# A change to a kernel

A Trainium2 kernel in raw Bass. Each change is traced through the code before it is run; then its result is given, and at the end why.

## The inputs

From the reference program:

~~~python
D_MODEL = 1024
BATCH = 1
SEQ = 256
DEPTH = 2
GRID_W = 64
CTX_LEN = 256
HEAD_DIM = 64
ROPE_THETA = 10000.0
NORM_EPS = 1e-6
Q_BLOCK = 128
NEG_INF = -1e30
ADA_CHUNKS = 6
NA_HEADS = 8
NA_WIN_H = 8
NA_WIN_W = 16
DIFF_HEADS = 4
DIFF_V_DIM = 2 * HEAD_DIM
GQA_Q_HEADS = 8
GQA_KV_HEADS = 2
GQA_GROUP = GQA_Q_HEADS // GQA_KV_HEADS
MLA_HEADS = 8
MLA_NOPE = 64
MLA_ROPE = 32
MLA_QK = MLA_NOPE + MLA_ROPE
MLA_V = 64
MLA_Q_RANK = 256
MLA_KV_RANK = 128
D_FF = 2816
N_EXPERTS = 8
TOP_K = 2
D_FF_EXPERT = 3584
MOE_BLOCK = 128
N_EVEN = (DEPTH + 1) // 2
N_ODD = DEPTH // 2
EVEN_COLS = (NA_HEADS * HEAD_DIM, NA_HEADS * HEAD_DIM, NA_HEADS * HEAD_DIM,
             DIFF_HEADS * 2 * HEAD_DIM, DIFF_HEADS * 2 * HEAD_DIM, DIFF_HEADS * DIFF_V_DIM)
ODD_COLS = (GQA_Q_HEADS * HEAD_DIM, GQA_KV_HEADS * HEAD_DIM, GQA_KV_HEADS * HEAD_DIM,
            MLA_Q_RANK, MLA_KV_RANK, MLA_ROPE)
EVEN_IN = sum(EVEN_COLS)
ODD_IN = sum(ODD_COLS)
~~~

The reference program's inputs, by name, type and shape:

~~~text
x: float32 [1, 256, 1024]
c: float32 [1, 1024]
ctx: float32 [1, 256, 1024]
c_ctx: float32 [1024]
ada_w: float32 [2, 1024, 6144]
ada_b: float32 [2, 6144]
norm1_g: float32 [2, 1024]
norm2_g: float32 [2, 1024]
ev_w_in: float32 [1, 1024, 3072]
ev_w_out: float32 [1, 1024, 1024]
na_q_g: float32 [1, 64]
na_k_g: float32 [1, 64]
na_rpb: float32 [1, 8, 15, 31]
diff_q_g: float32 [1, 64]
diff_k_g: float32 [1, 64]
diff_lq1: float32 [1, 64]
diff_lk1: float32 [1, 64]
diff_lq2: float32 [1, 64]
diff_lk2: float32 [1, 64]
diff_subln_g: float32 [1, 128]
ffn_w_gate: float32 [1, 1024, 2816]
ffn_w_up: float32 [1, 1024, 2816]
ffn_w_down: float32 [1, 2816, 1024]
od_w_in: float32 [1, 1024, 1184]
od_w_out: float32 [1, 1024, 1024]
gqa_q_g: float32 [1, 64]
gqa_k_g: float32 [1, 64]
mla_cq_g: float32 [1, 256]
mla_w_uq: float32 [1, 256, 768]
mla_ckv_g: float32 [1, 128]
mla_w_ukv: float32 [1, 128, 1024]
mla_q_g: float32 [1, 96]
mla_k_g: float32 [1, 96]
moe_router: float32 [1, 1024, 8]
moe_w1: float32 [1, 8, 1024, 3584]
moe_w3: float32 [1, 8, 1024, 3584]
moe_w2: float32 [1, 8, 3584, 1024]
~~~

## The kernel

This version passes the check below. Parts that the changes do not touch are left out, as marked.

~~~python
import math
from contextlib import ExitStack
import numpy as np
import concourse.bass as bass
from concourse import mybir
F32 = mybir.dt.float32
F32R = mybir.dt.float32r
I32 = mybir.dt.int32
ALU = mybir.AluOpType
ACT = mybir.ActivationFunctionType
AX = mybir.AxisListType
P = 128
D = 1024
KT = D // P
S_LAT = 256
S_ALL = 512
GRID_W = 64
# ... lines 18 to 27 left out
NE = 8
# ... lines 29 to 31 left out
CAP = 128
ROUNDS = -(-S_LAT // CAP)
LAM_INIT = 0.8 - 0.6 * math.exp(-0.3 * 0)
RING = 4
SLOT = 4096
# ... lines 37 to 63 left out
def rope_table(dim, tile):
    pos = np.arange(tile * P, tile * P + P)
# ... lines 66 to 74 left out
def shape_constants():
# ... lines 76 to 85 left out
    col = np.arange(GRID_W)
# ... lines 87 to 91 left out
class Chain:
    def __init__(self, eng, sem, reg=None, per=0):
        self.eng, self.sem, self.reg, self.per, self.n = eng, sem, reg, per, 0
    def after(self, ins):
        ins.then_inc(self.sem, 1)
        self.n += 1
        self.eng.wait_ge(self.sem, self.n if self.reg is None else self.reg * self.per + self.n)
def build_kernel(nc, a, out):
    with ExitStack() as ctx:
        def sb(name, shape, dt=F32):
            return ctx.enter_context(nc.sbuf_tensor(name, shape, dt))
        def sem(name):
            return ctx.enter_context(nc.semaphore(name))
        xT = sb("xT", [P, KT, S_ALL])
# ... lines 106 to 112 left out
        ada = sb("ada", [P, 2, 48, 2])
# ... lines 114 to 125 left out
        ring012 = sb("ring", [P, RING - 1, SLOT])
# ... lines 127 to 130 left out
        etab = sb("etab", [P, 3 * FU])
        with ExitStack() as early:
            ring3 = early.enter_context(nc.sbuf_tensor("ring3", [P, SLOT], F32))
            work = early.enter_context(nc.sbuf_tensor("work", [P, 16384], F32))
            hT = early.enter_context(nc.sbuf_tensor("hT", [P, KT, S_ALL], F32))
            scr = early.enter_context(nc.sbuf_tensor("scr", [P, 11, 512], F32))
        with ExitStack() as dense:
            dense.enter_context(nc.sbuf_tensor("ring3_kept", [P, SLOT], F32))
# ... lines 139 to 142 left out
            dense.enter_context(nc.sbuf_tensor("scr_kept", [P, 6, 512], F32))
            fsb = dense.enter_context(nc.sbuf_tensor("fsb", [P, FU], F32R))
        assert 16384 == (KT + 2 * HALF_T[0]) * S_ALL
        whi = sb("whi", [P, URING, UNIT], F32R)
        wlo = sb("wlo", [P, URING, UNIT], F32R)
# ... lines 148 to 158 stand in the diff
            return cst[:, o + lo:o + (w if hi is None else hi)]
        def vv(name):
            o, w = VEC_AT[name]
            return vec[:, o:o + w]
        ident = cv("ident")
        def rope_of(dim, tile):
            o = tile * 2 * dim
            n = "rope64" if dim == 64 else "rope32"
            return cv(n, o, o + dim), cv(n, o + dim, o + 2 * dim)
        def area(o, *dims):
            n = int(np.prod(dims))
            v = work[:, o:o + n]
# ... lines 171 to 179 left out
        QcT = area(0, 4, S_LAT)
        KcT = area(1024, 2, S_ALL)
        QdT = area(2048, 8, S_LAT)
# ... lines 183 to 185 left out
        cqT = area(10752, 2, S_LAT)
# ... lines 187 to 189 left out
        htok = btf[:, 0:2 * D].rearrange("p (a b) -> p a b", b=D)
        NI = ROUNDS * NE + 1
        def tail(o, *dims):
            n = int(np.prod(dims))
            v = btf[:, 2 * D + o:2 * D + o + n]
            if len(dims) == 2:
# ... lines 196 to 205 stand in the diff
        tn = [scr[:, 6 + i, :] for i in range(3)]
        acc = scr[:, 2:6, :]
# ... lines 208 to 218 left out
        for j in range(FT // 2):
            order += [("F0", j), ("A1", j)]
# ... lines 221 to 258 left out
        for nm in ("n00", "n01", "n10", "n11"):
# ... lines 260 to 262 left out
        for nm in ("L0", "L1", "UQ"):
            proj[nm] = {k: sem(f"proj{nm}_{k}") for k in
                        ("done", "squared", "reduced", "root", "taken", "normed", "rotated", "turned", "stored")}
        att = {}
        for nm in ("A0", "A1"):
            att[nm] = {k: sem(f"att{nm}_{k}") for k in
                       ("score", "max", "exp", "inverse", "scaled", "mixed", "turned", "copied", "pv", "out",
                        "osq", "ored", "oroot")}
        outp = {}
        for nm in ("O0", "O1"):
# ... lines 273 to 282 left out
        tok_rd = sem("expert_tokens_ready")
        rt_mm = sem("router_logits_done")
        rt_sel = sem("router_choice_ready")
        rt_ein = sem("router_exp_in")
# ... lines 287 to 300 stand in the diff
        m_silu = sem("expert_silu_ready")
        m_mul = sem("expert_hidden_ready")
        m_t = sem("expert_hidden_turned")
        m_hh = sem("expert_hidden_high_ready")
# ... lines 305 to 312 stand in the diff
                return 4 * j + (16 if j >= 6 else 0)
            return 24 + 4 * j + (20 if j >= 4 else 0)
        unit_src = []
        gate_at, up_at, down_at = {}, {}, {}
        for nm, js in (("F0", range(0, 6)), ("D0", range(0, 4)), ("F0", range(6, 11)), ("D0", range(4, 8))):
            for j in js:
                assert first_unit(nm, j) == len(unit_src)
                for q in range(2):
                    for z in range(2):
                        cs = slice(q * P, (q + 1) * P)
                        if nm == "F0":
# ... lines 324 to 349 left out
        for nm in ("O0", "O1"):
# ... lines 351 to 385 left out
        for c, t in [(0, 0), (0, 1)] + [(1, t) for t in range(4)] + [(2, t) for t in range(4)]:
# ... lines 387 to 400 left out
            elif c == 1:
# ... lines 402 to 409 left out
                if t < 2:
                    cq = tb[:, 256:512].unsqueeze(1)
                    un["groups"].append(dict(src=ps[b][:, 256:512].unsqueeze(1), sq=(256, 512), nh=1, hd=256,
                                             dst=cq, gain=vv("mla_cq_g"), outs=[cq], rope=None))
# ... lines 414 to 474 left out
        def att_plan(layer):
# ... lines 476 to 511 left out
            pairs = groups = banks = mixes = scales = 0
            for jb in jobs:
                jb["pair"], jb["group"], jb["banks0"] = pairs, groups, banks
                if jb["kind"] == "head":
# ... lines 516 to 518 left out
                banks += 2 if jb["kind"] == "head" else 1
                if jb["kind"] != "sub":
                    pairs += 1
                groups += jb["last"]
                jb["banks"], jb["mixes"], jb["scales"] = banks, mixes, scales
            by_pair = [jb for jb in jobs if jb["kind"] != "sub"]
            squares = sum(1 for jb in by_pair if jb["last"] and jb["kind"] == "diff")
            return dict(jobs=jobs, pairs=by_pair, squares=squares, outs=groups - squares, banks=banks)
        plans = {"A0": att_plan(0), "A1": att_plan(1)}
        LAG_TURN, LAG_PV = 2, 3
        NSTEP = {nm: len(pl["jobs"]) + LAG_PV + 1 for nm, pl in plans.items()}
        ROOT_STEP = 20
        def job_at(pl, i):
# ... lines 532 to 537 stand in the diff
            def load(g, dst, src, wait=True):
                if g >= RING and wait:
                    sp.wait_ge(*released[g - RING])
                sp.dma_start(dst, src).then_inc(slot_full[slot_of(g)], 16)
            def cols(w, c0, n):
                return w[:, c0:c0 + n].rearrange("(k p) n -> p k n", p=P)
            sp.dma_start(cond[:, :], a["cond"]).then_inc(s_cond, 16)
            sp.dma_start(xT[:, :, 0:S_LAT], a["xT"].rearrange("(k p) n -> p k n", p=P)).then_inc(s_x, 16)
            sp.dma_start(xT[:, :, S_LAT:S_ALL], a["ctxT"].rearrange("(k p) n -> p k n", p=P)).then_inc(s_x, 16)
# ... lines 547 to 553 stand in the diff
                    w, c0 = square[nm]
                    load(g, slot3(g, 512), cols(w, c0 + 512 * j, 512))
                elif nm == "F0":
                    load(g, slot3(g, 256)[:, 0:KT, :], cols(a["ffn_w_gate"], 256 * j, 256))
                    load(g, slot3(g, 256)[:, KT:2 * KT, :], cols(a["ffn_w_up"], 256 * j, 256), wait=False)
                elif nm == "D0":
                    r0 = (j // 4) * HALF_T[0] * P
                    rows = slice(r0, r0 + HALF_T[j // 4] * P)
# ... lines 562 to 568 left out
            def expert_chunk(e, c):
# ... lines 570 to 572 left out
                return m.rearrange("p (a b) -> p a b", b=D), w2[e, c - 14]
            def expert_load(e, c, sem_, value):
# ... lines 575 to 594 stand in the diff
            pool.memset(ones[:, :], 1.0).then_inc(s_ones, 1)
            rp = a["rpb"]
            pool.wait_ge(slot_full[3], 16)
            for rr in range(2):
                for h in range(8):
                    off = (h * RPB_DR + 1 - rr) * RPB_ROW + GRID_W - 1
                    pool.dma_start(bt[rr * 64:rr * 64 + 64, h, :, :],
                                   bass.AP(rp.tensor, off, [[2 * GRID_W - 2, 64], [RPB_ROW, 6], [1, 64]])).then_inc(s_bt, 16)
            pool.wait_ge(gain_rd, 1)
            def rotate(nm):
                s = proj[nm]
                for un in units[nm]:
# ... lines 607 to 612 left out
                    for gr in un["groups"]:
# ... lines 614 to 619 left out
                                ch.after(pool.tensor_tensor(o, gr["dst"], gb, ALU.mult))
# ... lines 621 to 623 left out
                            ch.after(pool.tensor_tensor(gr["dst"], gr["dst"], gb, ALU.mult))
# ... lines 625 to 632 left out
                        for c in range(2):
                            for ax in range(2):
                                ins = pool.tensor_tensor(b4[:, :, ax, c, :], x4[:, :, ax, 1 - c, :],
                                                         s4[:, ax, c, :].unsqueeze(1).to_broadcast([P, nh, q]), ALU.mult)
                        ch.after(ins)
                        for o in gr["outs"]:
                            ch.after(pool.tensor_tensor(o[:, :, r0:r0 + rl], va, vb, ALU.add))
                    pool.sem_inc(s["rotated"], 1)
            def att_pool(nm):
                s, pl = att[nm], plans[nm]
                for jb in pl["jobs"]:
                    if jb["kind"] != "head":
# ... lines 645 to 647 left out
                    for e in range(2):
                        c = (2 * i + e) % 64
                        pr = prob[2 * (i % 3) + e][:, 0:jb["nk"]]
# ... lines 651 to 663 stand in the diff
            act.dma_start(adab[:, :, :].rearrange("p a b -> p (a b)"), a["adab"]).then_inc(s_cst, 16)
            act.dma_start(ng[:, :, :, :].rearrange("p a b c -> p (a b c)"), a["ng"]).then_inc(s_cst, 16)
# ... lines 666 to 670 left out
            def root(nm, nt, summed=1):
                s = norm[nm]
                act.wait_ge(s["summed"], summed)
                act.activation(rt[:, 0:nt], ps[6][:, 0:nt], ACT.Sqrt, bias=eps[:, 0:1], scale=1.0 / D)\
                   .then_inc(s["root"], 1)
            def shift(nm, l, w, nt):
                s = norm[nm]
                n = 0
                for c in range(nt // S_LAT):
                    for k in range(KT):
                        n += 1
                        act.wait_ge(s["scaled"], n)
                        hv = hT[:, k, c * S_LAT:(c + 1) * S_LAT]
                        act.activation(hv, hv, ACT.Identity, bias=ada[:, l, 24 * w + k, c:c + 1])\
                           .then_inc(s["ready"], 1)
            def proj_act(nm):
# ... lines 687 to 706 left out
                def store(un):
                    v = un["v"]
                    act.wait_ge(s["turned"], v + 1)
                    bank = ps[4 + v % 2]
                    dst, rows = un["store"]
# ... lines 712 to 724 left out
            def att_act(nm):
                s, pl = att[nm], plans[nm]
                tiles = 0
                for i in range(NSTEP[nm]):
# ... lines 729 to 733 left out
                    if is_pair(jb):
                        n = jb["pair"]
                        for e in range(2):
                            c = (2 * n + e) % 64
                            act.wait_ge(s["max"], 2 * n + e + 1)
                            if n >= 3 and e == 0:
                                act.wait_ge(s["turned"], pl["pairs"][n - 3]["banks"])
# ... lines 741 to 744 left out
                    if jb is not None and jb["last"]:
# ... lines 746 to 753 left out
                        else:
                            act.activation(hT[:, 4 * jb["half"]:4 * jb["half"] + 4, t * P:(t + 1) * P],
                                           bank[:, :].rearrange("p (a b) -> p a b", b=P), ACT.Copy).then_inc(s["out"], 1)
                    jb = job_at(pl, i - LAG_TURN)
                    if jb is not None:
                        for e in range(2 if jb["kind"] == "head" else 1):
                            act.wait_ge(s["turned"], jb["banks0"] + e + 1)
# ... lines 761 to 771 left out
            for k in range(KT):
                if k >= 4:
                    act.wait_ge(norm["n00"]["summed"], k - 3)
                act.activation(sq[k % 4], xT[:, k, :], ACT.Square).then_inc(norm["n00"]["square"], 1)
            act.wait_ge(eps_set, 1)
            root("n00", S_ALL, KT)
            for j in range(4):
# ... lines 779 to 781 left out
                act.activation(adar[0:2, j % 2, :], ps[j % 2][0:2, :], ACT.Copy).then_inc(ada_row, 1)
# ... lines 783 to 788 left out
            def unit_high(u):
# ... lines 790 to 794 left out
                act.activation(unit_parts(u)[0], w, ACT.Copy).then_inc(f_hi, 1)
# ... lines 796 to 804 left out
            for u in range(UF, NUF + UF + 1):
                if u - UF - 1 in up_at:
                    f = up_at[u - UF - 1]
                    act.wait_ge(mul_rd, 2 + f + 1)
                    act.activation(hidh[:, kept(f), :], hbuf[f % 2], ACT.Copy).then_inc(f_hh, 1)
# ... lines 810 to 822 left out
            root("n11", S_LAT)
            shift("n11", 1, 1, S_LAT)
            for t in range(2):
                for hh in range(2):
                    act.wait_ge(tok_t, 2 * t + hh + 1)
                    act.activation(htok[:, t, hh * 512:(hh + 1) * 512], ps[2 * t + hh][:, :], ACT.Copy).then_inc(tok_rd, 1)
            act.wait_ge(rt_ein, 1)
# ... lines 830 to 836 stand in the diff
                    act.activation(xgr[:, 0, 4 * hh:4 * hh + 4, :], v3(ps[4 + hh][:, :], CAP), ACT.Copy)\
# ... lines 838 to 843 stand in the diff
                for h in range(NU):
                    if h == 3:
# ... lines 846 to 851 left out
                    if h % 4 == 2 and 0 <= j < 7:
                        act.wait_ge(m_t, n * 7 + (j + 1))
                        act.activation(hidr[:, 0, QF * j:QF * j + QF, :], v3(ps[2 + j % 2][:, :], CAP), ACT.Copy)\
# ... lines 855 to 859 left out
                        act.wait_ge(mslot_full[c % MRING], n * 112 + 16 * (c // MRING + 1))
                    act.wait_ge(m_pe, n * NU + (h + 1))
# ... lines 862 to 867 stand in the diff
            dve.memset(eps[:, :], EPS).then_inc(eps_set, 1)
            dve.wait_ge(s_cst, 80)
            for n in ("na_q_g", "diff_q_g", "gqa_q_g"):
                dve.tensor_scalar(vv(n), vv(n), HD ** -0.5, None, ALU.mult)
            dve.tensor_scalar(vv("mla_q_g"), vv("mla_q_g"), float(MLA_QK) ** -0.5, None, ALU.mult)
            dve.tensor_scalar(vv("diff_subln_g"), vv("diff_subln_g"), 1.0 - LAM_INIT, None, ALU.mult).then_inc(gain_rd, 1)
            dots = tn[2]
            ch.after(dve.tensor_tensor(dots[:, 0:64], vv("diff_lq1"), vv("diff_lk1"), ALU.mult))
            ch.after(dve.tensor_tensor(dots[:, 64:128], vv("diff_lq2"), vv("diff_lk2"), ALU.mult))
            dve.tensor_reduce(lamt[:, 0:2], v3(dots[:, 0:128], 64), AX.X, ALU.add).then_inc(lam_in, 1)
            def lam_dve():
                dve.wait_ge(lam_ex, 1)
                ch.after(dve.tensor_tensor(lamt[:, 4:5], lamt[:, 3:4], lamt[:, 2:3], ALU.subtract))
                ch.after(dve.tensor_scalar(lamt[:, 5:6], lamt[:, 4:5], -LAM_INIT, None, ALU.add))
            def bias_dve():
                dve.wait_ge(s_bt, 16 * 16)
                btv = bt[:, :, :, :].rearrange("p h u c -> p (h u) c")
                ch.after(dve.tensor_tensor(btv, btv, cv("mask").unsqueeze(1).to_broadcast([P, 48, GRID_W]), ALU.add))
            adam = ada[:, :, :, :].rearrange("p l m c -> p (l m) c")
            adabm = adab[:, :, :].rearrange("p l m -> p (l m)")
            def acc_step(g, par, nq, k, q, base):
# ... lines 889 to 892 left out
                col = scond[:, 2 * k + q:2 * k + q + 1]
# ... lines 894 to 902 left out
            def acc_take(n, m, nq):
                dve.wait_ge(sum_rd, n + 1)
                ms = slice(m, m + 4)
                dve.tensor_tensor(adam[:, ms, 0:nq], ps[6 + n % 2][:, 0:8].rearrange("p (m c) -> p m c", c=2)[:, :, 0:nq],
                                  adabm[:, ms].unsqueeze(2).to_broadcast([P, 4, nq]), ALU.add).then_inc(take_rd, 1)
# ... lines 908 to 914 left out
            def norm_dve(nm, l, w, nt):
# ... lines 916 to 918 left out
                for c in range(nt // S_LAT):
                    for k in range(KT):
                        tc = slice(c * S_LAT, (c + 1) * S_LAT)
                        dve.scalar_tensor_tensor(out=hT[:, k, tc], in0=xT[:, k, tc], scalar=amod[:, l, w, k, c:c + 1],
                                                 in1=rstd[:, tc], op0=ALU.mult, op1=ALU.mult).then_inc(s["scaled"], 1)
            def proj_dve(nm, between=lambda x: None):
# ... lines 925 to 947 left out
                def second(un):
# ... lines 949 to 952 left out
                    if v >= 3:
                        dve.wait_ge(s["turned"], v - 2)
                    o = 0
                    for gr in un["groups"]:
                        ins = dve.tensor_tensor(gr["dst"], gr["src"],
                                                rs8[:, v % 4, o:o + gr["nh"]].unsqueeze(2)
                                                .to_broadcast([P, gr["nh"], gr["hd"]]), ALU.mult)
# ... lines 960 to 962 left out
                            ins = dve.tensor_tensor(gr["dst"], gr["dst"],
                                                    gr["gain"].unsqueeze(1).to_broadcast([P, gr["nh"], gr["hd"]]), ALU.mult)
                    ins.then_inc(s["normed" if un.get("assembled") else "taken"], 1)
                pend = None
                for x, un in enumerate(us):
                    ahead = pend is not None and bool(pend.get("assembled"))
# ... lines 969 to 981 left out
            def att_dve(nm):
                s, pl = att[nm], plans[nm]
                for i in range(NSTEP[nm] + 1):
# ... lines 985 to 997 left out
                    if is_pair(jb):
# ... lines 999 to 1004 left out
                        else:
# ... lines 1006 to 1010 left out
                            dve.scalar_tensor_tensor(out=p1, in0=p1, scalar=rsum[:, c + 1:c + 2], in1=p0,
                                                     op0=ALU.mult, op1=ALU.add).then_inc(s["mixed"], 1)
                    elif jb is not None:
# ... lines 1014 to 1017 left out
                        dve.tensor_tensor(o3, o3, vv("diff_subln_g").unsqueeze(1).to_broadcast([P, 4, P]),
                                          ALU.mult).then_inc(s["mixed"], 1)
                    jb = job_at(pl, i - LAG_PV - 1)
                    if jb is not None and jb["last"] and jb["kind"] == "diff":
# ... lines 1022 to 1024 left out
                        dve.tensor_reduce(ssf[:, 4 * t:4 * t + 4], v3(osq, P), AX.X, ALU.add).then_inc(s["ored"], 1)
# ... lines 1026 to 1053 left out
            dve.tensor_tensor(adam[:, 0:16, :], ps[7][:, 0:32].rearrange("p (m c) -> p m c", c=2),
                              adabm[:, 0:16].unsqueeze(2).to_broadcast([P, 16, 2]), ALU.add).then_inc(ada_rd, 1)
# ... lines 1056 to 1095 left out
            dve.sem_inc(mul_rd, 2)
# ... lines 1097 to 1117 left out
            for u in range(UF, NUF + UF + 1):
                if u - UF - 1 in up_at:
# ... lines 1120 to 1124 left out
                    dve.tensor_tensor(hbuf[f % 2], sq[f % 2], ps[2 * (f % 2) + 1][:, :], ALU.mult).then_inc(mul_rd, 1)
# ... lines 1126 to 1157 left out
            def R(i):
                return ro[:, i, :, :]
            def B(ap):
                return ap.unsqueeze(2).to_broadcast([P, 2, NE])
            col = [ro[:, 16 + i, 0, 0:2] for i in range(8)]
            rank = cv("rank").unsqueeze(1).to_broadcast([P, 2, NE])
            dve.wait_ge(rt_mm, 1)
            ch.after(dve.tensor_copy(R(0), ps[5][:, 0:2 * NE].rearrange("p (t e) -> p t e", e=NE)))
            def best(src, eq, one, m):
                ch.after(dve.tensor_reduce(m, src, AX.X, ALU.max))
                ch.after(dve.tensor_tensor(eq, src, B(m), ALU.is_equal))
                ch.after(dve.tensor_tensor(eq, eq, rank, ALU.mult))
                ch.after(dve.tensor_reduce(col[7], eq, AX.X, ALU.max))
                ch.after(dve.tensor_tensor(one, eq, B(col[7]), ALU.is_equal))
            best(R(0), R(1), R(2), col[0])
            ch.after(dve.scalar_tensor_tensor(out=R(3), in0=R(2), scalar=-3e38, in1=R(0), op0=ALU.mult, op1=ALU.add))
            best(R(3), R(1), R(4), col[1])
            dve.tensor_tensor(R(5), R(2), R(4), ALU.add).then_inc(rt_sel, 1)
            dve.tensor_tensor(ro[:, 7, 0, 0:2], col[1], col[0], ALU.subtract).then_inc(rt_ein, 1)
            dve.wait_ge(rt_ex, 1)
# ... lines 1178 to 1215 stand in the diff
                    dve.tensor_tensor(xgr[:, 1, 4 * hh:4 * hh + 4, :], v3(ps[4 + hh][:, :], CAP),
# ... lines 1217 to 1240 stand in the diff
                        dve.tensor_tensor(hidtok[:, j % 2, :], sg[:, j % 2, :], ps[5 + 2 * (j % 2)][:, :], ALU.mult)\
                           .then_inc(m_mul, 1)
                    j = (h - 10) // 4
                    if h % 4 == 2 and 0 <= j < 7:
                        dve.wait_ge(m_hh, n * 7 + (j + 1))
# ... lines 1246 to 1266 stand in the diff
                pe.wait_ge(slot_full[slot_of(g)], 16 * loads_upto(g))
            def norm_pe(nm, nt, total):
                s = norm[nm]
                pe.wait_ge(s["square"], 1)
                pe.matmul(ps[6][:, 0:nt], ones[:, :], total[:, 0:nt], start=True, stop=True).then_inc(s["summed"], 1)
            def ada_first():
                def turn(j):
                    pe.wait_ge(ada_row, j + 1)
                    for q in range(4):
                        c = 2 * (4 * j + q)
                        ins = pe.transpose(ps[7][:, c:c + 2], adar[0:2, j % 2, q * P:(q + 1) * P], ident[0:2, 0:2])
# ... lines 1278 to 1292 left out
            def ada_sum(n, par, nq, i=None):
                pe.wait_ge(acc_rd, n + 1 if i is None else i * 2 + (n + 1))
# ... lines 1295 to 1300 left out
            def proj_pe(nm, between=lambda x: None):
                s, us = proj[nm], units[nm]
                def turn(un):
# ... lines 1304 to 1310 left out
                    ins.then_inc(s["turned"], 1)
# ... lines 1312 to 1327 left out
            def att_pe(nm):
                s, pl = att[nm], plans[nm]
                for i in range(NSTEP[nm]):
# ... lines 1331 to 1339 left out
                    if is_pair(jb):
                        n, g = jb["pair"], jb["group"]
                        bank = ps[6 + g % 2]
                        pe.wait_ge(s["copied"], jb["banks"])
# ... lines 1344 to 1361 left out
                    if jb is not None:
                        pe.wait_ge(s["copied"], jb["banks0"])
                        for e in range(2 if jb["kind"] == "head" else 1):
# ... lines 1365 to 1375 left out
                            ins.then_inc(s["turned"], 1)
            def out_pe(nm, an, nt):
                s = outp[nm]
                pe.wait_ge(att[an]["out"], plans[an]["outs"])
                pe.wait_ge(att[an]["copied"], plans[an]["banks"])
# ... lines 1381 to 1413 left out
            def gate_up(c, nq, i=None):
                for q in range(2):
                    f = 2 * c + q
                    pe.wait_ge(mul_rd, f + 1 if i is None else i * 4 + (f + 1))
                    for z in range(2):
                        u = first_unit("F0", c) + 2 * q + z
                        pe.wait_ge(f_lo, u + 1 if i is None else i * 8 + (u + 1))
# ... lines 1421 to 1468 left out
            for t in range(2):
                for k in range(KT):
                    pe.matmul(ps[5][:, t * NE:(t + 1) * NE], hT[:, k, t * P:(t + 1) * P], rtr[:, k, :],
                              start=(k == 0), stop=(k == KT - 1)) if not (t == 1 and k == KT - 1) else \
                        pe.matmul(ps[5][:, t * NE:(t + 1) * NE], hT[:, k, t * P:(t + 1) * P], rtr[:, k, :],
                                  start=False, stop=True).then_inc(rt_mm, 1)
            for t in range(2):
                for hh in range(2):
                    for q in range(4):
                        ins = pe.transpose(ps[2 * t + hh][:, q * P:(q + 1) * P],
                                           hT[:, 4 * hh + q, t * P:(t + 1) * P], ident)
                    ins.then_inc(tok_t, 1)
            pe.wait_ge(rt_sel, 1)
            up = cv("upper")
            ch0, ch1 = ro[:, 5, 0, :], ro[:, 5, 1, :]
            pe.matmul(ps[4][:, 0:NE], up, ch0, start=True, stop=True)
            pe.matmul(ps[4][:, NE:2 * NE], ones[:, :], ch0, start=True, stop=False)
            pe.matmul(ps[4][:, NE:2 * NE], up, ch1, start=False, stop=True)
            pe.matmul(ps[4][:, 2 * NE:3 * NE], ones[:, :], ch0, start=True, stop=False)
            pe.matmul(ps[4][:, 2 * NE:3 * NE], ones[:, :], ch1, start=False, stop=True).then_inc(rt_pos, 1)
            pe.wait_ge(tok_rd, 4)
# ... lines 1490 to 1497 stand in the diff
                        for t in range(2):
# ... lines 1499 to 1515 stand in the diff
                    hi, lo = whi[:, h % URING, :], wlo[:, h % URING, :]
                    if h == 0:
                        pe.wait_ge(m_xl, n * 2 + 2)
                    pe.wait_ge(m_lo, n * NU + (h + 1))
                    if c < 14:
# ... lines 1521 to 1524 left out
                        for k in range(4):
                            kk = 4 * half + k
                            ws = slice(k * 512, (k + 1) * 512)
                            pe.matmul(bank[:, :], xgr[:, 0, kk, :], hi[:, ws], start=(kk == 0), stop=False)
                            pe.matmul(bank[:, :], xgr[:, 0, kk, :], lo[:, ws], start=False, stop=False)
                            ins = pe.matmul(bank[:, :], xgr[:, 1, kk, :], hi[:, ws], start=False, stop=(kk == KT - 1))
                        ins.then_inc(m_pe, 1)
# ... lines 1532 to 1538 stand in the diff
                            f = QF * j + 2 * half + q
                            for z in range(2):
                                ws = slice(q * D + z * 512, q * D + z * 512 + 512)
                                pe.matmul(ps[z][:, :], hidr[:, 0, f, :], hi[:, ws], start=(f == 0), stop=False)
                                pe.matmul(ps[z][:, :], hidr[:, 0, f, :], lo[:, ws], start=False, stop=False)
# ... lines 1544 to 1563 stand in the diff
                                               ident)
# ... lines 1565 to 1572 stand in the diff
    x = {k: np.asarray(v) for k, v in inputs.items()}
    def tiles(v):
        v = v.reshape(v.shape[:-1] + (v.shape[-1] // P, P))
        return np.moveaxis(v, -1, 0)
    rpb = np.zeros((8, RPB_DR, 2 * GRID_W - 1), np.float32)
# ... lines 1578 to 1580 left out
    arrays = {
        "xT": x["x"][0].T, "ctxT": x["ctx"][0].T,
# ... lines 1583 to 1602 left out
~~~

## The check

Each version is built for the chip and then run in the instruction-level simulator with its race detector on. The run must end, and the outputs must be finite and agree with the reference within bounds. A version can fail by a data race, a semaphore race, a deadlock, NaN or inf, wrong values, a read of memory that it has not written, or a refusal by the build. The simulator fills memory that was never written with NaN and refuses most reads of bytes that still belong to an earlier tile.

## Change 1, to the kernel above

~~~diff
--- before.py
+++ after.py
@@ -148,11 +148,13 @@
         hidr = sb("hidr", [P, 2, FTE, CAP], F32R)
         xgr = sb("xgr", [P, 2, KT, CAP], F32R)
         ytok = sb("ytok", [P, D])
-        pgT = sb("pgT", [P, S_LAT])
+        xtok = sb("xtok", [P, D])
         hidtok = sb("hidtok", [P, 2, QF * P])
         sg = sb("sg", [P, 2, QF * P])
         sel = sb("sel", [P, 2, CAP])
-        gsel = sb("gsel", [P, 2, CAP])
+        slot_i = sb("slot_i", [P, 2, 2], I32)
+        xs = nc.dram_tensor("expert_tokens", ((ROUNDS * NE + 1) * CAP, D), F32, kind="Internal").ap()
+        ys = nc.dram_tensor("expert_outputs", (ROUNDS * NE * CAP, D), F32, kind="Internal").ap()
         ps = [ctx.enter_context(nc.psum_tensor(f"ps{b}", [P, 512], F32)) for b in range(8)]
         def cv(name, lo=0, hi=None):
             o, w = CST_AT[name]
@@ -196,10 +198,9 @@
                 return v.rearrange("p (a b) -> p a b", b=dims[1])
             return v.rearrange("p (a b c) -> p a b c", b=dims[1], c=dims[2])
         ro = tail(0, 24, 2, NE)
-        posr = tail(384, 2, NI)
-        gat = tail(384 + 2 * NI, 2, NI)
-        chs = tail(384 + 4 * NI, 2, NI)
-        kn = tail(384 + 6 * NI, 3, P)
+        kn = tail(384, 3, P)
+        zeros = work[:, 15360:16384]
+        pick = [[ring012[:, 0, (2 * c + t) * D:(2 * c + t + 1) * D] for t in range(2)] for c in range(2)]
         mslot = [ring012[:, i, :] for i in (1, 2, 0)]
         sq = [scr[:, i, :] for i in range(4)]
         rt, rstd = scr[:, 4, :], scr[:, 5, :]
@@ -287,14 +288,22 @@
         rt_ex = sem("router_exp_ready")
         rt_pos = sem("router_positions_done")
         items_rd = sem("item_count_ready")
-        m_init = sem("expert_buffers_cleared")
+        z_set = sem("zeros_set")
+        s_zero = sem("item_rows_cleared")
+        idx_rd = sem("item_rows_ready")
+        xs_rd = sem("token_rows_stored")
+        x_full = sem("expert_tokens_loaded")
+        y_st = sem("expert_output_stored")
+        y_last = sem("last_expert_output_stored")
+        pick_rd = [sem(f"choices_loaded{t}") for t in range(2)]
+        c_first = sem("first_choice_scaled")
+        c_both = sem("choices_summed")
+        c_turn = sem("choices_turned")
+        c_add = sem("choices_added")
         m_sel = sem("expert_select_ready")
         m_gat = sem("expert_gathered")
         m_xh = sem("expert_tokens_high_ready")
         m_xl = sem("expert_tokens_low_ready")
-        m_gsel = sem("expert_gates_ready")
-        m_pgt = sem("expert_gates_turned")
-        m_pg = sem("expert_gates_copied")
         m_hi = sem("unit_high_ready")
         m_lo = sem("unit_low_ready")
         m_pe = sem("unit_used")
@@ -305,8 +314,6 @@
         m_hl = sem("expert_hidden_low_ready")
         m_ya = sem("expert_sum_copied_by_act")
         m_yb = sem("expert_sum_copied_by_dve")
-        m_sc = sem("expert_scattered")
-        m_add = sem("expert_added")
         s_out = sem("output_stored")
         def first_unit(nm, j):
             if nm == "F0":
@@ -532,6 +539,8 @@
             return pl["jobs"][i] if 0 <= i < len(pl["jobs"]) else None
         def is_pair(jb):
             return jb is not None and jb["kind"] != "sub"
+        def gate_of(c, t):
+            return ro[:, 19 + c, 0, t:t + 1]
         block = ctx.enter_context(nc.Block())
         @block.sync
         def _(sp):
@@ -547,7 +556,15 @@
             square = {"A0a": (a["ada_w"][0], 0), "A0b": (a["ada_w"][0], 2048), "A1": (a["ada_w"][1], 0),
                       "W0": (a["ev_w_in"], 0), "O0": (a["ev_w_out"], 0), "W1": (a["od_w_in"], 0),
                       "O1": (a["od_w_out"], 0)}
+            xs_rows = xs.rearrange("(n p) d -> p n d", p=P)
             for g, (nm, j) in enumerate(order):
+                if nm == "F0" and 2 <= j <= 4:
+                    n0, n1 = ((0, 6), (6, 12), (12, NI))[j - 2]
+                    sp.wait_ge(z_set, 1)
+                    sp.dma_start(xs_rows[:, n0:n1, :], zeros.unsqueeze(1).to_broadcast([P, n1 - n0, D])).then_inc(s_zero, 16)
+                if (nm, j) == ("F0", 5):
+                    sp.dma_start(ys[NE * CAP:, :].rearrange("(n p) d -> p n d", p=P),
+                                 zeros.unsqueeze(1).to_broadcast([P, NE, D])).then_inc(s_zero, 16)
                 if (nm, j) == ("W1", 2):
                     load(g, rslot(g)[:, 0:KT * 160].rearrange("p (a b) -> p a b", b=160), cols(a["od_w_in"], 1024, 160))
                 elif nm in square:
@@ -575,20 +592,37 @@
                 sp.wait_ge(sem_, value)
                 dst, src = expert_chunk(e, c)
                 sp.dma_start(dst, src).then_inc(mslot_full[c % MRING], 16)
+            sp.sem_inc(y_st, 32)
             for c in range(MCH):
                 if c < MRING:
                     expert_load(0, c, *released[PRE - 1 - (3, 2, 0)[c]])
                 else:
                     expert_load(0, c, m_lo, 2 * (c - MRING) + 2)
+                if c == 12:
+                    sp.wait_ge(xs_rd, 64)
+                    sp.wait_ge(m_gat, 2)
+                    sp.dma_start(xtok[:, :], xs[CAP:2 * CAP, :]).then_inc(x_full, 16)
             sp.wait_ge(items_rd, 1)
             total = sp.value_load(nit[0:1, 0:1], min_val=NE, max_val=NE * ROUNDS)
             with sp.Fori(1, total) as n:
                 e = n % NE
                 for c in range(MCH):
                     expert_load(e, c, m_lo, n * NU + 2 * (c - MRING) + 2)
-            sp.wait_ge(m_add, total + 1)
-            sp.dma_start(out.rearrange("(k p) n -> p k n", p=P), xT[:, :, 0:S_LAT]).then_inc(s_out, 16)
-            sp.wait_ge(s_out, 16)
+                    if c == 5:
+                        sp.wait_ge(m_ya, n + 1)
+                        sp.wait_ge(m_yb, n + 1)
+                        sp.dma_start(ys[bass.ds((n - 1) * CAP, CAP), :], ytok[:, :]).then_inc(y_st, 16)
+                    if c == 12:
+                        sp.wait_ge(m_gat, n * 2 + 2)
+                        sp.dma_start(xtok[:, :], xs[bass.ds((n + 1) * CAP, CAP), :]).then_inc(x_full, 16)
+            sp.wait_ge(m_ya, total + 1)
+            sp.wait_ge(m_yb, total + 1)
+            sp.dma_start(ys[bass.ds((total - 1) * CAP, CAP), :], ytok[:, :]).then_inc(y_last, 16)
+            outk = out.rearrange("(k p) n -> p k n", p=P)
+            for i in range(4):
+                sp.wait_ge(c_add, i + 1)
+                sp.dma_start(outk[:, 2 * i:2 * i + 2, :], xT[:, 2 * i:2 * i + 2, 0:S_LAT]).then_inc(s_out, 16)
+            sp.wait_ge(s_out, 64)
         @block.gpsimd
         def _(pool):
             ch = Chain(pool, p_step)
@@ -651,13 +685,30 @@
                         pool.tensor_scalar(pr, pr, rsum[:, c:c + 1], 1.0, ALU.mult, ALU.mult).then_inc(s["scaled"], 1)
             rotate("L0")
             att_pool("A0")
+            pool.wait_ge(att["A0"]["turned"], plans["A0"]["banks"])
+            pool.memset(zeros, 0.0).then_inc(z_set, 1)
             for f in range(FT):
                 pool.wait_ge(f_hh, f + 1)
+                if f == 10:
+                    pool.wait_ge(s_zero, 64)
                 pool.tensor_tensor(hidl[:, kept(f), :], hbuf[f % 2], hidh[:, kept(f), :].bitcast(F32), ALU.subtract)\
                     .then_inc(f_hl, 1)
             rotate("L1")
             rotate("UQ")
             att_pool("A1")
+            pool.wait_ge(tok_rd, 4)
+            pool.wait_ge(s_zero, 64)
+            pool.wait_ge(idx_rd, 1)
+            for t in range(2):
+                for c in range(2):
+                    pool.indirect_dma_start(xs, bass.IndirectOffsetOnAxis(ap=slot_i[:, c, t:t + 1], axis=0),
+                                            htok[:, t, :], None).then_inc(xs_rd, 16)
+            pool.wait_ge(y_last, 16)
+            for t in range(2):
+                for c in range(2):
+                    pool.indirect_dma_start(pick[c][t], None, ys,
+                                            bass.IndirectOffsetOnAxis(ap=slot_i[:, c, t:t + 1], axis=0))\
+                        .then_inc(pick_rd[t], 16)
         @block.scalar
         def _(act):
             ch = Chain(act, a_step)
@@ -830,7 +881,6 @@
             act.activation(ro[:, 8, 0, 0:2], ro[:, 7, 0, 0:2], ACT.Exp).then_inc(rt_ex, 1)
             act.wait_ge(items_rd, 1)
             total = act.value_load(nit[0:1, 0:1], min_val=NE, max_val=NE * ROUNDS)
-            act.wait_ge(m_init, 1)
             def tokens_high(n):
                 for hh in range(2):
                     act.wait_ge(m_gat, hh + 1 if n is None else n * 2 + (hh + 1))
@@ -838,6 +888,7 @@
                        .then_inc(m_xh, 1)
             def sum_copy(n):
                 act.wait_ge(m_pe, n * NU + URING)
+                act.wait_ge(y_st, n * 16 + 16)
                 act.activation(ytok[:, 0:512], ps[0][:, :], ACT.Copy).then_inc(m_ya, 1)
             tokens_high(None)
             with act.Fori(0, total) as n:
@@ -862,6 +913,9 @@
                     act.activation(whi[:, h % URING, :], mslot[(h // 2) % MRING][:, (h % 2) * UNIT:(h % 2 + 1) * UNIT],
                                    ACT.Copy).then_inc(m_hi, 1)
             sum_copy(total)
+            for t in range(2):
+                act.wait_ge(pick_rd[t], 32)
+                act.activation(pick[0][t], pick[0][t], ACT.Copy, scale=gate_of(0, t)).then_inc(c_first, 1)
         @block.vector
         def _(dve):
             ch = Chain(dve, d_step)
@@ -1178,38 +1232,29 @@
             ch.after(dve.tensor_scalar(col[2], ro[:, 8, 0, 0:2], 1.0, None, ALU.add))
             ch.after(dve.reciprocal(col[3], col[2]))
             ch.after(dve.tensor_tensor(col[4], col[3], ro[:, 8, 0, 0:2], ALU.mult))
-            ch.after(dve.tensor_tensor(R(9), R(2), B(col[3]), ALU.mult))
-            ch.after(dve.tensor_tensor(R(10), R(4), B(col[4]), ALU.mult))
-            ch.after(dve.tensor_tensor(R(11), R(9), R(10), ALU.add))
             dve.wait_ge(rt_pos, 1)
-            dve.memset(posr[:, :, NI - 1:NI], 0.0)
-            dve.memset(gat[:, :, NI - 1:NI], 0.0)
-            dve.memset(chs[:, :, NI - 1:NI], 0.0)
-            for r in range(ROUNDS):
-                rs = slice(r * NE, (r + 1) * NE)
-                dve.tensor_scalar(posr[:, :, rs], ps[4][:, 0:2 * NE].rearrange("p (t e) -> p t e", e=NE),
-                                  -float(r * CAP), None, ALU.add)
-                dve.tensor_copy(gat[:, :, rs], R(11))
-                dve.tensor_copy(chs[:, :, rs], R(5))
+            pos = ps[4][:, 0:2 * NE].rearrange("p (t e) -> p t e", e=NE)
+            first = ro[:, 23, 0, 0:2]
+            ch.after(dve.tensor_copy(first, pos[:, :, 0]))
+            for t in range(2):
+                ins = dve.tensor_scalar(sel[:, t, :], cv("iota"), first[:, t:t + 1], R(5)[:, t, 0:1],
+                                        ALU.is_equal, ALU.mult)
+            ins.then_inc(m_sel, 1)
+            dve.tensor_scalar(R(12), pos, float(CAP), float((NE - 1) * CAP), ALU.is_ge, ALU.mult)
+            ch.after(dve.scalar_tensor_tensor(out=R(13), in0=rank, scalar=-float(CAP), in1=pos, op0=ALU.mult, op1=ALU.add))
+            ch.after(dve.tensor_tensor(R(13), R(12), R(13), ALU.add))
+            dve.tensor_tensor(R(14), R(13), R(2), ALU.mult)
+            ch.after(dve.tensor_tensor(R(15), R(13), R(4), ALU.mult))
+            dve.tensor_reduce(ro[:, 22, 0, 0:2], R(14), AX.X, ALU.add)
+            ch.after(dve.tensor_reduce(ro[:, 22, 1, 0:2], R(15), AX.X, ALU.add))
+            dve.tensor_scalar(slot_i[:, :, :], ro[:, 22, :, 0:2], float(NE * CAP), None, ALU.add).then_inc(idx_rd, 1)
             ch.after(dve.reduce_max(col[5][:, 0:1], ps[4][:, 2 * NE:3 * NE], AX.X))
             ch.after(dve.tensor_scalar(col[5][:, 1:2], col[5][:, 0:1], float(CAP), float(NE), ALU.is_gt, ALU.mult))
             assert ROUNDS == 2
             dve.tensor_scalar(nit[:, 0:1], col[5][:, 1:2], float(NE), None, ALU.add).then_inc(items_rd, 1)
             dve.wait_ge(items_rd, 1)
             total = dve.value_load(nit[0:1, 0:1], min_val=NE, max_val=NE * ROUNDS)
-            pf = posr[:, :, :].rearrange("p t n -> p (t n)")
-            gf = gat[:, :, :].rearrange("p t n -> p (t n)")
-            cf = chs[:, :, :].rearrange("p t n -> p (t n)")
-            dve.memset(ps[0][:, :], 0.0)
-            dve.memset(ps[1][:, :], 0.0)
-            dve.memset(pgT[:, :], 0.0).then_inc(m_init, 1)
             dve.sem_inc(m_mul, 2)
-            def choose(dst, m, table):
-                for t in range(2):
-                    pc = pf[:, t * NI:t * NI + 1] if m is None else pf[:, bass.ds(m + t * NI, 1)]
-                    tc = table[:, t * NI:t * NI + 1] if m is None else table[:, bass.ds(m + t * NI, 1)]
-                    ins = dve.tensor_scalar(dst[:, t, :], cv("iota"), pc, tc, ALU.is_equal, ALU.mult)
-                return ins
             def tokens_low(n):
                 for hh in range(2):
                     dve.wait_ge(m_xh, hh + 1 if n is None else n * 2 + (hh + 1))
@@ -1217,24 +1262,13 @@
                                       xgr[:, 0, 4 * hh:4 * hh + 4, :].bitcast(F32), ALU.subtract).then_inc(m_xl, 1)
             def sum_copy(n):
                 dve.wait_ge(m_pe, n * NU + URING)
+                dve.wait_ge(y_st, n * 16 + 16)
                 dve.tensor_copy(ytok[:, 512:1024], ps[1][:, :]).then_inc(m_yb, 1)
-            def add(n, i):
-                dve.wait_ge(m_sc, n * 4 + (i + 1))
-                for q in range(2):
-                    d = 2 * i + q
-                    ins = dve.scalar_tensor_tensor(out=xT[:, d, 0:S_LAT], in0=ps[i][:, q * S_LAT:(q + 1) * S_LAT],
-                                                   scalar=ada[:, 1, 40 + d, 0:1], in1=xT[:, d, 0:S_LAT],
-                                                   op0=ALU.mult, op1=ALU.add)
-                if i == 3:
-                    ins.then_inc(m_add, 1)
-            choose(sel, None, cf).then_inc(m_sel, 1)
             tokens_low(None)
             with dve.Fori(0, total) as n:
                 for h in range(NU):
                     if h == 3:
                         sum_copy(n)
-                    if 5 <= h < 9:
-                        add(n, h - 5)
                     j = (h - 6) // 4
                     if h % 4 == 2 and 0 <= j < 7:
                         dve.wait_ge(m_silu, n * 7 + (j + 1))
@@ -1246,21 +1280,24 @@
                         hs = slice(QF * j, QF * j + QF)
                         dve.tensor_tensor(hidr[:, 1, hs, :], v3(ps[2 + j % 2][:, :], CAP),
                                           hidr[:, 0, hs, :].bitcast(F32), ALU.subtract).then_inc(m_hl, 1)
-                    if h == 9:
-                        choose(gsel, n, gf).then_inc(m_gsel, 1)
-                    if h == 17:
-                        dve.wait_ge(m_pgt, n + 1)
-                        dve.tensor_copy(pgT[:, :], ps[0][:, 0:S_LAT]).then_inc(m_pg, 1)
-                    if h == 29:
-                        choose(sel, n + 1, cf).then_inc(m_sel, 1)
                     if h == 37:
                         tokens_low(n + 1)
                     dve.wait_ge(m_hi, n * NU + (h + 1))
                     dve.tensor_tensor(wlo[:, h % URING, :], mslot[(h // 2) % MRING][:, (h % 2) * UNIT:(h % 2 + 1) * UNIT],
                                       whi[:, h % URING, :].bitcast(F32), ALU.subtract).then_inc(m_lo, 1)
             sum_copy(total)
-            for i in range(4):
-                add(total, i)
+            for t in range(2):
+                dve.wait_ge(pick_rd[t], 32)
+                dve.wait_ge(c_first, t + 1)
+                dve.scalar_tensor_tensor(out=pick[1][t], in0=pick[1][t], scalar=gate_of(1, t), in1=pick[0][t],
+                                         op0=ALU.mult, op1=ALU.add).then_inc(c_both, 1)
+            for d in range(KT):
+                dve.wait_ge(c_turn, KT + d + 1)
+                ins = dve.scalar_tensor_tensor(out=xT[:, d, 0:S_LAT], in0=ps[d // 2][:, (d % 2) * S_LAT:(d % 2 + 1) * S_LAT],
+                                               scalar=ada[:, 1, 40 + d, 0:1], in1=xT[:, d, 0:S_LAT],
+                                               op0=ALU.mult, op1=ALU.add)
+                if d % 2 == 1:
+                    ins.then_inc(c_add, 1)
         @block.tensor
         def _(pe):
             def arrived(g):
@@ -1490,8 +1527,8 @@
             pe.wait_ge(items_rd, 1)
             total = pe.value_load(nit[0:1, 0:1], min_val=NE, max_val=NE * ROUNDS)
             pe.sem_inc(m_pe, URING)
-            def gather(n):
-                pe.wait_ge(m_sel, 1 if n is None else n + 1)
+            def gather_first():
+                pe.wait_ge(m_sel, 1)
                 for hh in range(2):
                     for q in range(4):
                         d = 4 * hh + q
@@ -1499,17 +1536,14 @@
                             ins = pe.matmul(ps[4 + hh][:, q * CAP:(q + 1) * CAP], htok[:, t, d * P:(d + 1) * P],
                                             sel[:, t, :], start=(t == 0), stop=(t == 1))
                     ins.then_inc(m_gat, 1)
-            def scatter(n):
-                for d in range(KT):
-                    if d == 0:
-                        pe.wait_ge(m_ya, n + 1)
-                        pe.wait_ge(m_yb, n + 1)
-                    ins = pe.matmul(ps[d // 2][:, (d % 2) * S_LAT:(d % 2 + 1) * S_LAT],
-                                    ytok[:, d * P:(d + 1) * P], pgT[:, :], start=True, stop=True)
-                    if d % 2 == 1:
-                        ins.then_inc(m_sc, 1)
-            gather(None)
-            pe.wait_ge(m_init, 1)
+            def turn_tokens(n):
+                pe.wait_ge(x_full, n * 16 + 16)
+                for hh in range(2):
+                    for q in range(4):
+                        d = 4 * hh + q
+                        ins = pe.transpose(ps[4 + hh][:, q * CAP:(q + 1) * CAP], xtok[:, d * P:(d + 1) * P], ident)
+                    ins.then_inc(m_gat, 1)
+            gather_first()
             with pe.Fori(0, total) as n:
                 for h in range(NU):
                     c, half = h // 2, h % 2
@@ -1532,7 +1566,8 @@
                     else:
                         j = c - 14
                         if h == 28:
-                            pe.wait_ge(m_pg, n + 1)
+                            pe.wait_ge(m_ya, n + 1)
+                            pe.wait_ge(m_yb, n + 1)
                         if half == 0:
                             pe.wait_ge(m_hl, n * 7 + (j + 1))
                         for q in range(2):
@@ -1544,20 +1579,10 @@
                                 ins = pe.matmul(ps[z][:, :], hidr[:, 1, f, :], hi[:, ws], start=False,
                                                 stop=(f == FTE - 1))
                         ins.then_inc(m_pe, 1)
-                    if h == 1:
-                        scatter(n)
-                    if h == 12:
-                        pe.wait_ge(m_gsel, n + 1)
-                        pe.wait_ge(m_add, n + 1)
-                        for t in range(2):
-                            ins = pe.transpose(ps[0][:, t * P:(t + 1) * P], gsel[:, t, :], ident)
-                        ins.then_inc(m_pgt, 1)
                     j = (h - 6) // 4
                     if h % 4 == 2 and 0 <= j < 7:
                         pe.wait_ge(m_mul, n * 7 + (j + 3))
-                        if j < 2:
-                            pe.wait_ge(m_add, n + 1)
-                        else:
+                        if j >= 2:
                             pe.wait_ge(m_hl, n * 7 + (j - 1))
                         for q in range(QF):
                             ins = pe.transpose(ps[2 + j % 2][:, q * P:(q + 1) * P], hidtok[:, j % 2, q * P:(q + 1) * P],
@@ -1565,8 +1590,15 @@
                         ins.then_inc(m_t, 1)
                     if h == 32:
                         pe.wait_ge(m_mul, n * 7 + 9)
-                        gather(n + 1)
-            scatter(total)
+                        turn_tokens(n)
+            for t in range(2):
+                pe.wait_ge(c_both, t + 1)
+                if t == 0:
+                    pe.wait_ge(m_ya, total + 1)
+                    pe.wait_ge(m_yb, total + 1)
+                for d in range(KT):
+                    o = (d % 2) * S_LAT + t * P
+                    pe.transpose(ps[d // 2][:, o:o + P], pick[1][t][:, d * P:(d + 1) * P], ident).then_inc(c_turn, 1)
 def kernel(**inputs):
     import concourse.bacc as _bacc
     from concourse.bass_utils import run_bass_kernel_spmd as _run
~~~

### Trace

1. Hunks in order.
   - Buffers: pgT and gsel go; xtok `[P, D]`, slot_i `[P,2,2]` I32, and DRAM xs (17*128 rows) and ys (16*128 rows) come.
   - Views: posr, gat and chs go; kn moves to 384; zeros is `work[:, 15360:16384]`; pick is four 1024-word tiles in `ring012[:, 0]`.
   - Semaphores: m_init, m_gsel, m_pgt, m_pg, m_sc and m_add go; z_set, s_zero, idx_rd, xs_rd, x_full, y_st, y_last, pick_rd and c_* come.
   - SP clears xs and half of ys, loads xtok, stores ytok, and stores out in four parts.
   - Pool clears zeros, scatters tokens and gathers outputs.
   - ACT and DVE sum_copy wait on y_st; a combine tail is added.
   - DVE computes slot_i in place of the tables.
   - PE turns xtok instead of gathering, drops scatter, and turns the combined rows into ps[0..3].

2. Clearing. Does zeros survive until the DMAs have read it? Pool runs `pool.memset(zeros, 0.0).then_inc(z_set, 1)`, and SP waits z_set. Three xs DMAs and one ys DMA give s_zero 64. The assert makes work (8+24)*512 words. If hidl is its last 12*512 words, kept f=10 begins at 30*512 = 15360, and `if f == 10` waits s_zero 64. The ys clear precedes the load of F0 j=5, which feeds f=10, so that wait does not deadlock. What attention kept at 15360 is in left-out lines.

3. Row numbers. Item r*NE+e at position pos-r*CAP gives e*CAP + pos + r*(NE-1)*CAP. R(12) is `(pos >= CAP) * 7*128`. R(13) adds pos - rank*CAP, and the final +NE*CAP fits rank = NE-e, whose constant is left out. R(2) and R(4) are the one-hot choices. `ro[:, 22]` is col[6], which no printed line uses; `ro[:, 23]` is col[7], whose last use was in best; gates 19 and 20 are col[3] and col[4]. Each pair of producers is followed by a chain wait on the later instruction before their consumer, and DVE is in-order, so that wait covers both. slot_i is written before idx_rd, which Pool waits for. All ps[4] reads precede items_rd, which PE waits for before gather_first.

4. Scatter. Pool waits `tok_rd` 4, `s_zero` 64 and `idx_rd` 1. Token positions within an expert are unique, so rows within each DMA and across the four are distinct. SP reads xs only after xs_rd 64.

5. xtok. The preloop load raises x_full to 16. PE at n=0, h=32 waits 16 and raises m_gat from 2 to 4. SP at n=1 waits m_gat 4 before overwriting xtok, and x_full becomes 32. At n=total-1=15 the load reads rows 16*128 up to 17*128, inside xs.

6. ytok. y_st begins at 32 from `sp.sem_inc(y_st, 32)`. sum_copy(0) needs 16 and sum_copy(1) needs 32, both met. SP at n=1 waits m_ya and m_yb 2, stores item 0, and y_st reaches 48, which sum_copy(2) needs. sum_copy(total) needs 16*total+16 = 32+16*(total-1), so every loop store has landed. SP waits at c=5, after issuing a load that needed n*NU+6 units of that trip, so h=3 is already passed and no cycle forms. The Trainium skill's page "DMA: Bandwidth & Descriptors" asks for a DMA semaphore that is 0 at first DMA use. The start value of 32 departs from that; whether the check tests it is not shown.

7. Removed memsets of ps[0] and ps[1]: does sum_copy(0) read unwritten data? Token transposes wrote all 512 columns of ps[0..3], so the values are finite, and that ytok is never stored. PE first writes ps[0] at h=28 after m_ya and m_yb n+1.

8. Removed m_add for j<2. ps[2] was last read in the previous trip for j=6. PE waited `m_hl` n*7+7 before its last down chunk, which closes ps[2] and ps[3] alike. For n=0, tok_rd 4 covers both.

9. Gather. y_last follows sum_copy(total), which waits m_pe total*NU+URING, so slot 0 of the ring is consumed. Every ys store has landed. Each pick_rd[t] collects two DMAs and is read only at the full 32. ACT scales pick[0][t], and DVE adds it to pick[1][t] after c_first; c_both then releases PE.

10. Final transposes. PE runs t=0, d=0..7 (c_turn 1..8), then t=1, d=0..7 (9..16). Output is `ps[d // 2][:, o:o + P]` with `o = (d % 2) * S_LAT + t * P`. DVE at d=0 waits `c_turn, KT + d + 1` = 9 and reads ps[0] columns 0..255. The columns it needs are complete: t=0 d=0 is increment 1 and t=1 d=0 is increment 9.

11. Is ps[0] quiet at count 9? The next PE instruction is t=1, d=1, which also goes to ps[0], columns 384..511, on the same 128 partitions. PE has no wait between them; its only waits in this block stand before `for d in range(KT)`. DVE has no wait for count 10 before its first read. So a TensorE write and a VectorE read of bank 0 are unordered. The same repeats at d=2 against d=3 in ps[1], at d=4 against 5, and at d=6 against 7. The removed scatter raised m_sc only at `if d % 2 == 1`, once the bank was whole; the new code raises c_turn at every d.

12. Do disjoint columns save it? The Trainium skill's "PSUM — Partial Sum Buffer" says that a TensorE write and a VectorE read of one bank and quadrant at once collide even at disjoint columns, and that the hardware does not arbitrate. They do not save it. Could DVE always be late? c_both 2 precedes the t=1 transposes, so DVE is normally parked on count 9 and wakes while PE goes on to d=1. No ordering edge exists.

13. Output stores. c_add rises on odd d, and SP stores two tiles each time; four stores reach s_out 64. These are ordered. SBUF grows by about 2 KiB, and the total cannot be formed from printed lines.

14. Weighing: loops, indices and DMA handshakes close on the printed lines, apart from the nonzero start of y_st. The combine tail leaves PE writing the second half of a bank while DVE may read the first. The forecast is a PSUM bank conflict on ps[0] at the first final add.

Verdict before the run: it fails with a data race (chance of passing: 24 in 100).

### Result

The version failed with a data race.

~~~text
PsumBankConflict: PSUM bank conflict (core 0): DVE READ(ps0) and the earlier PE WRITE(ps0) both use PSUM bank 0, partitions 0-31, and nothing orders them: the earlier instruction is PE instruction #7362 and engine DVE is only synchronized with PE instructions through #7361.
Prior Instruction I-8694 :  PE Matmult out=[dt.float32@ps0_set+384:[[512, 128], [1, 128]]] in=[dt.float32@cst_set:[[840, 128], [1, 128]], dt.float32@ring_set+3200:[[12288, 128], [1, 128]]] start_tensor_calc=True stop_tensor_calc=True is_transpose=True tile_size=(128, 128) tile_position=(0, 0)  update:S[choices_turned]++1
Current Instruction I-4631 : DVE TensorScalarPtr wait:S[choices_turned]>=9 out=[dt.float32@xT_set:[[4096, 128], [1, 256]]] in=[dt.float32@ps0_set:[[512, 128], [1, 256]], dt.float32@ada_set+176:[[192, 128], [1, 1]], dt.float32@xT_set:[[4096, 128], [1, 256]]] op0=AluOpType.mult reverse0=False op1=AluOpType.add reverse1=False apply_transpose=False is_tensor_scalar_addr=False is_scalar_tensor_tensor=True is_tensor_tensor_scan=False negate_second_output=False 
~~~

## Trying a fix

Step 11 found this: DVE's first final add waits for `choices_turned` 9, which is PE #7361, but #7362 still writes ps0 from column 384 (increment 10). The wait must cover the whole bank, so counts 10, 12, 14 and 16 are needed for ps[0] to ps[3].

~~~diff
--- before.py
+++ after.py
@@ -1293,5 +1293,5 @@
                                          op0=ALU.mult, op1=ALU.add).then_inc(c_both, 1)
             for d in range(KT):
-                dve.wait_ge(c_turn, KT + d + 1)
+                dve.wait_ge(c_turn, KT + 2 * (d // 2) + 2)
                 ins = dve.scalar_tensor_tensor(out=xT[:, d, 0:S_LAT], in0=ps[d // 2][:, (d % 2) * S_LAT:(d % 2 + 1) * S_LAT],
                                                scalar=ada[:, 1, 40 + d, 0:1], in1=xT[:, d, 0:S_LAT],
~~~

Both reads of a bank now follow its last transpose, and PE then writes only later banks. The largest wait, 16, equals the increments PE makes, and PE waits on nothing that these adds produce, so no deadlock forms. The remaining risk is a value error in the row numbers, whose rank constant is left out, or a fault in the output stores that the stop hid. Most earlier handshakes had already run, so a pass is likely. Chance of passing: 89 in 100.

The patched version passed the check.

The run confirms that the wait for a whole bank removes the conflict, and the check found no second fault behind it; the patched version was not run on a chip. The patch cures the fault. It gives up only the overlap of a bank's even-d add with that bank's last transpose, which was the hazard itself. The pass also settles the forecast's doubt about the left-out rank constant for the checked inputs.

## Why change 1 failed

The deciding rule is bank ownership, not overlapping bytes. It stands in the message and in the Trainium skill's "PSUM — Partial Sum Buffer". The same page reports wrong reads and status 1004, so a chip would be harmed whenever the two accesses overlap (not run). Before the change, `add` began with `dve.wait_ge(m_sc, n * 4 + (i + 1))`, one wait per bank `ps[i]`, which held both of that bank's reads back until PE had left it.

The trace in hindsight. The forecast was right. Steps 10 and 11 decided it, and step 12 closed the escape through disjoint columns.

Step 2's layout of hidl, what attention left at 15360, and step 3's rank constant rested on left-out lines. The patched version keeps all of these, so the check accepts them. It also keeps step 6's `sp.sem_inc(y_st, 32)` before the first DMA, the departure from the page's advice; the check accepts that start value, which settles nothing for a chip.

To carry over. When a consumer's wait moves from once per PSUM bank to once per slice, check what the TensorEngine writes next after the awaited increment: if that write goes to the same bank and quadrant and nothing orders it against the read, complete columns do not make the read safe.
